# A change to a kernel

A Trainium2 kernel in raw Bass. Each change is traced through the code before it is run; then its result is given, and at the end why.

## The inputs

From the reference program:

~~~python
D_MODEL = 1024
BATCH = 1
SEQ = 256
DEPTH = 1
DEC_BATCH = 8
DEC_SEQ = 8
PAST_LEN = 2048
PAGE_SIZE = 128
MIX_WIDTH = D_MODEL
POOL_WIDTH = MIX_WIDTH // 2
GMLP_WIDTH = MIX_WIDTH - POOL_WIDTH
POOL_WINDOWS = (2, 4, 8, 16)
N_POOL_GROUPS = len(POOL_WINDOWS)
POOL_GROUP = POOL_WIDTH // N_POOL_GROUPS
POOL_HIST = max(POOL_WINDOWS) - 1
CHUNK = 128
N_GMLP_HEADS = 4
GMLP_HEAD = GMLP_WIDTH // N_GMLP_HEADS
IN_WIDTH = POOL_WIDTH + 2 * GMLP_WIDTH
N_EXPERT_GROUPS = 4
EXPERTS_PER_GROUP = 8
N_EXPERTS = N_EXPERT_GROUPS * EXPERTS_PER_GROUP
TOP_K_INNER = 2
D_EXPERT = D_MODEL // 2
PLE_DIM = 256
EPS = 1e-6
kernel_name = 'hybrid_pool_gmlp_hmoe_decode_step'
_drawn_inputs = setup_inputs
def setup_inputs(seed: int = 0) -> dict:
    key = jax.random.key(seed)
    ks = jax.random.split(key, 32)
    f = jnp.float32
    nrm = lambda k, shape, s: jax.random.normal(k, shape, f) * s
    gain = lambda k, shape: 1.0 + 0.05 * jax.random.normal(k, shape, f)
    return {
        'x_prompt': nrm(ks[0], (BATCH, SEQ, D_MODEL), 1.0),
        'x_sample': nrm(ks[1], (DEC_BATCH, DEC_SEQ, D_MODEL), 1.0),
        'state_pool': nrm(ks[2], (DEPTH, DEC_BATCH, POOL_HIST, POOL_WIDTH), 0.5),
        'p_prompt': nrm(ks[3], (DEPTH, BATCH, SEQ, PLE_DIM), 1.0),
        'p_sample': nrm(ks[4], (DEPTH, DEC_BATCH, DEC_SEQ, PLE_DIM), 1.0),
        'g_mix': gain(ks[5], (DEPTH, D_MODEL)),
        'w_in': nrm(ks[6], (DEPTH, D_MODEL, IN_WIDTH), D_MODEL ** -0.5),
        'w_pool': nrm(ks[7], (DEPTH, N_POOL_GROUPS, POOL_GROUP, POOL_GROUP), POOL_GROUP ** -0.5),
        'pool_scale': gain(ks[8], (DEPTH, POOL_WIDTH)),
        'g_v': gain(ks[9], (DEPTH, GMLP_WIDTH)),
        'b_v': nrm(ks[10], (DEPTH, GMLP_WIDTH), 0.02),
        'w_spatial': nrm(ks[11], (DEPTH, N_GMLP_HEADS, CHUNK, CHUNK), CHUNK ** -0.5),
        'b_spatial': gain(ks[12], (DEPTH, N_GMLP_HEADS, CHUNK)),
        'w_out': nrm(ks[13], (DEPTH, MIX_WIDTH, D_MODEL), MIX_WIDTH ** -0.5),
        'g_ffn': gain(ks[14], (DEPTH, D_MODEL)),
        'w_rg': nrm(ks[15], (DEPTH, D_MODEL, N_EXPERT_GROUPS), D_MODEL ** -0.5),
        'b_rg': nrm(ks[16], (DEPTH, N_EXPERT_GROUPS), 0.01),
        'w_re': nrm(ks[17], (DEPTH, D_MODEL, N_EXPERTS), D_MODEL ** -0.5),
        'b_re': nrm(ks[18], (DEPTH, N_EXPERTS), 0.01),
        'w_eg': nrm(ks[19], (DEPTH, N_EXPERTS, D_MODEL, D_EXPERT), D_MODEL ** -0.5),
        'w_eu': nrm(ks[20], (DEPTH, N_EXPERTS, D_MODEL, D_EXPERT), D_MODEL ** -0.5),
        'w_ed': nrm(ks[21], (DEPTH, N_EXPERTS, D_EXPERT, D_MODEL), D_EXPERT ** -0.5),
        'w_ple': nrm(ks[22], (DEPTH, PLE_DIM, D_MODEL), PLE_DIM ** -0.5),
        'g_ple': gain(ks[23], (DEPTH, D_MODEL)),
        'w_ple_gate': nrm(ks[24], (DEPTH, D_MODEL, D_MODEL), D_MODEL ** -0.5),
        'g_final': gain(ks[25], (D_MODEL,)),
    }
def setup_inputs(seed=0):
    import zlib
    import numpy as np
    out = dict(_drawn_inputs(seed))
    spreads = {}
    factors = {'b_v': 2.726, 'b_rg': 4.766, 'b_re': 5.126, 'g_ple': 7.73}
    for name, (base, spread) in spreads.items():
        noise = np.random.default_rng([zlib.crc32(name.encode()), seed]).standard_normal(out[name].shape)
        drawn = base * np.exp(spread * noise) if base else spread * noise
        out[name] = __import__('jax').numpy.asarray(drawn.astype(out[name].dtype))
    for name, factor in factors.items():
        out[name] = (out[name] * factor).astype(out[name].dtype)
    return out
~~~

## The kernel

This version passes the check below. Parts that the changes do not touch are left out, as marked.

~~~python
from contextlib import ExitStack
import numpy as np
import concourse.bass as bass
from concourse import mybir
from concourse.alu_op_type import AluOpType as ALU
ACT = mybir.ActivationFunctionType
AX = mybir.AxisListType
F32 = mybir.dt.float32
F32R = mybir.dt.float32r
BF16 = mybir.dt.bfloat16
I32 = mybir.dt.int32
U32 = mybir.dt.uint32
P = 128
D = 1024
KC = D // P
SEQ, DEC_B, DEC_L = 256, 8, 8
NS = DEC_B * DEC_L
NT = SEQ + NS
TILES = 3
ROWS = [P, P, NS]
W = 512
# ... lines 22 to 26 left out
NE = 32
# ... lines 28 to 30 left out
SLOTS = 48
PASSES = -(-NT // SLOTS)
HALF = 64
SPREAD = 3
ODD_END = HALF + SLOTS
PAIRS = NE // 2
RING = 6
BLOCK = 512
MBLOCKS = 8
UBLOCKS = 4
# ... lines 41 to 44 left out
ROUNDS = PAIRS + 1
# ... lines 46 to 58 left out
def build(nc, x_prompt, x_sample, state_pool, p_prompt, p_sample, g_mix, w_in, w_pool, pool_scale,
# ... lines 60 to 63 left out
    with ctx:
        ctx.enter_context(nc.allow_non_contiguous_dma(reason="small transposed weights"))
        def sem(name):
            return ctx.enter_context(nc.semaphore(name))
        hn_rows = nc.dram_tensor("hn_rows", (NT, D), F32, kind="Internal").ap()
# ... lines 69 to 86 left out
        xg = sb("xg", [P, D])
        ident = sb("ident", [P, P])
        fold = sb("fold", [P, SLOTS])
# ... lines 90 to 95 left out
        e_pair = sb("e_pair", [P, PAIRS])
        row_in = sb("row_in", [P, PAIRS + 1], I32)
        row_out = sb("row_out", [P, 2, PAIRS + 1], I32)
        cur = sb("cur", [P, 3], I32)
# ... lines 100 to 116 left out
        with ExitStack() as experts:
# ... lines 118 to 121 left out
            xr = sb("xr", [P, KC, 2, 2, HALF], F32R, experts)
            xz = sb("xz", [P, 2, P], F32, experts)
# ... lines 124 to 126 left out
            sg = sb("sg", [P, 4, SLOTS], F32, experts)
# ... lines 128 to 164 left out
        h_half = xg[0:NS, 0:BLOCK]
# ... lines 166 to 200 left out
        top_u, g_u = take_t(8).bitcast(U32), take_t(8).bitcast(U32)
# ... lines 202 to 205 left out
        r_a, r_b = (em.rearrange("p t e -> p (t e)")[:, n * PAIRS:(n + 1) * PAIRS] for n in range(2))
        taken[0] += taken[0] % 2
        before, ones_b = low_ones[:, 0, :], low_ones[:, 1, :]
        tok_f = cols[:, 68:68 + 2 * TILES].rearrange("p (t c) -> p t c", t=TILES)
        ps = ctx.enter_context(nc.psum_tensor("ps", [P, 8, 512], F32))
        p_gu, p_t, p_y, p_x = ps[:, 0:2, :], ps[:, 2, :], ps[:, 3:5, :], ps[:, 5:7, :]
        p_last = p_x
        IDX, FIRST_IDX, LOGITS, LOGIT_ROWS, PLACES = 7, 4, 6, 7, 5
        p_t = p_t[:, 0:2 * 4 * SLOTS].rearrange("p (g j s) -> p g j s", g=2, j=4)
# ... lines 215 to 218 left out
            return slice(half * NS, half * NS + NS) if t == TILES - 1 else slice(0, P)
        def halves_by_chunk(t):
            order = [(half, k) for half in range(2) for k in range(KC)]
            return sorted(order, key=lambda x: x[1]) if t == TILES - 1 else order
        x_in = [sem(f"x_in{t}") for t in range(TILES)]
        g_row_in, p_in, small_in, row_in_s = sem("g_row_in"), sem("p_in"), sem("small_in"), sem("bias_in")
        setup_in, wpl_in, rt_in = sem("setup_in"), sem("w_pool_in"), sem("w_router_in")
        g_mix_in, g_ffn_in = sem("g_mix_in"), sem("g_ffn_in")
        wv_in, wa_in, wu_in = [sem(f"w_v_in{c}") for c in range(2)], sem("w_a_in"), sem("w_u_in")
        wo_in = [sem(f"w_out_in{c}") for c in range(2)]
        gvb_in, bd_in = sem("gvb_in"), sem("bd_in")
        ple_in, last_in = sem("w_ple_in"), sem("last_half_in")
        raw_in = [sem(f"raw_in{s}") for s in range(RING)]
        second_in = sem("second_in")
        ident_s, const_s, pool_c = sem("ident_ready"), sem("consts_ready"), sem("pool_chain")
        ws_masked, bd_ready = sem("ws_masked"), sem("bd_ready")
        vec_c, pass_c = sem("vector_chain"), sem("pass_chain")
        sq, ms, rt_s = sem("squares_summed"), sem("mean_squares"), sem("roots")
        diag_s, rB_s, rB_f = sem("root_diagonals"), sem("root_rows"), sem("root_rows_copied")
        rt_g = sem("router_weights_gained")
        normed, nT_s, nT_f = sem("rows_normed"), sem("normed_transposed"), sem("transposes_copied")
        pT_s, pT_f, ple_s, ple_f = sem("p_transposed"), sem("pT_copied"), sem("ple_done"), sem("ple_copied")
        ht_s, set_s = sem("hist_in_transposed"), sem("spatial_weights_transposed")
        hist_f, wsp_f = sem("hist_copied"), sem("spatial_weights_copied")
        a_s, a_f, v_s, v_f, u_s, u_m, u_f = (sem(n) for n in (
            "a_done", "a_copied", "v_done", "v_gelu", "u_done", "u_scaled", "u_gelu"))
        v_ms, v_rt, v_n, v_out = sem("v_variance"), sem("v_root"), sem("v_normed"), sem("v_stored")
        hst_s, hst_f, hst_out = sem("hist_transposed"), sem("hist_rows_copied"), sem("hist_stored")
        pooled, pl_s, pl_f = sem("pooled"), sem("pool_mixed"), sem("pool_scaled")
        sp_s, sp_f, wo_s, h_s = sem("spatial_done"), sem("gated"), sem("w_out_done"), sem("h_ready")
        b_in, lg_f, rinv_s = sem("router_bias_in"), sem("logits_read"), sem("inverse_roots")
        wo3_s, hg_row_s = sem("w_out_low_chunks_done"), sem("last_rows_gained")
        hn_out, hist_kept = sem("hn_stored"), sem("hist_kept")
        lg_s, ge_s, e2_s, memb_s, pos_s = (sem(n) for n in (
            "logits_done", "group_exp", "second_exp", "members_ready", "places_done"))
        ex_in, ex2_in = sem("group_shifted"), sem("second_shifted")
        iota_s, sel_r, idx_s, rows_r, most_r = (sem(n) for n in (
            "slot_numbers", "selection_ready", "slots_picked", "slot_rows_ready", "most_ready"))
        pads, turns = sem("pads_zeroed"), sem("pool_turns")
        pass_done, scattered = sem("pass_done"), sem("all_scattered")
        hi_ready, lo_ready, unit_done = sem("hi_ready"), sem("lo_ready"), sem("unit_done")
        gu_copied, t_done, silu_done, h_step, hr_ready = (sem(n) for n in (
            "gate_up_copied", "gate_up_transposed", "silu_done", "hidden_step", "hidden_ready"))
        y_copied, y_added = sem("y_copied"), sem("y_added")
# ... lines 263 to 268 stand in the diff
            "rows_zeroed", "weights_placed", "weights_turned", "weights_copied"))
        half_y, half_a, mixed_s = sem("half_y_copied"), sem("half_y_added"), sem("last_pair_mixed")
        passes_s, more_in, more_s, more_w = (sem(n) for n in (
            "passes_done", "more_rows_in", "more_rows_added", "last_weights_again"))
        turn_again, gain_again, more_c = sem("turned_again"), sem("gained_again"), sem("more_chain")
        moe_in = [[sem(f"moe_in{t}_{c}") for c in range(2)] for t in range(TILES)]
        gate_in, gl_in, gc_in = sem("gate_in"), sem("last_gain_in"), sem("gate_gain_in")
        h2_s, sq2, ms2, rt2, hg_s = (sem(n) for n in (
            "moe_added", "squares2", "mean_squares2", "roots2", "last_gained"))
        tr2, cp2, gt_s, sig_s, h3_s, y_s, out_s = (sem(n) for n in (
            "transposed2", "copied2", "gate_done", "sigmoid_done", "h_final", "y_ready", "y_stored"))
        block = ctx.enter_context(nc.Block())
        def load_busiest(eng):
            eng.wait_ge(most_r, 1)
            return eng.value_load(most[0:1, 0:1], min_val=0, max_val=NT)
        def over_pass(eng, one_pass, before_more, after_more):
            busiest = one_pass(0)
            with eng.If(busiest > SLOTS):
                before_more()
                with eng.Fori(1, PASSES) as q:
                    with eng.If(busiest > q * SLOTS):
                        one_pass(q)
                after_more()
        def over_rounds(eng, q, step):
            step(q * ROUNDS, 0, q, True, False)
            if isinstance(q, int):
                step(q * ROUNDS + 1, 1, q, False, False)
            with eng.Fori(2 if isinstance(q, int) else 1, PAIRS) as i:
                step(q * ROUNDS + i, i, q, False, False)
            busiest = load_busiest(eng) if isinstance(q, int) else None
            step(q * ROUNDS + PAIRS, PAIRS, q, False, True)
            return busiest
        def nothing():
            pass
        def scattered_by(q, m):
            return (m if isinstance(q, int) else m - 1) * 16
        def has(u, first, last):
            down_b = u // 2 == 2
            return down_b if last else not (first and down_b)
        def counted(u, first, last):
            return {(True, False, 3): 3, (False, True, 4): 5, (False, True, 5): 7}.get((first, last, u), 1)
        def wait_for_buffer(eng, n, u, last, size):
            if last:
# ... lines 312 to 316 left out
        def _(sp):
# ... lines 318 to 346 left out
            def load_slots(n, i, slots, last=False):
                for slot in slots:
                    sp.wait_ge(unit_done, (n - 1) * UNITS + 2 * slot + 2)
                    kind, of_b = ((0, 0), (1, 0), (2, -1), (0, 1), (1, 1), (2, 0))[slot]
                    src = expert_w[kind][bass.ds(i * 2 + of_b, 1), :, :].rearrange("o p n -> (o p) n")
                    if last:
                        cut = UBLOCKS * BLOCK
                        sp.dma_start(ring[:, slot, 0:cut], src[:, 0:cut]).then_inc(raw_in[slot], 16)
                        sp.dma_start(ring[:, slot, cut:], src[:, cut:]).then_inc(last_in, 16)
                    else:
                        sp.dma_start(ring[:, slot, :], src).then_inc(raw_in[slot], 16)
# ... lines 358 to 366 left out
            def store_hn(t):
                sp.wait_ge(normed, t + 1)
                sp.dma_start(hn_rows[t * P:t * P + ROWS[t], :], hn_row[t]).then_inc(hn_out, 16)
            def first_pair():
                for slot, tenant, count, kind, e in ((1, v_s, TILES, 1, 0), (0, a_s, NG, 0, 0),
# ... lines 372 to 375 left out
                    if slot == 0:
                        store_mixer()
                        sp.wait_ge(const_s, 3)
                        for rows in (moe_rows, more_rows):
                            sp.dma_start(rows.rearrange("(j p) d -> p j d", p=P),
                                         xg[:, :].unsqueeze(1).to_broadcast([P, 2 * NT // P, D])).then_inc(zeroed, 16)
# ... lines 382 to 386 left out
            def one_pass(q):
# ... lines 388 to 399 left out
                with sp.Fori(2 if isinstance(q, int) else 1, PAIRS - 1) as i:
                    load_slots(n + i, i, (3, 4, 5))
                    load_slots(n + i + 1, i + 1, (0, 1, 2))
                load_slots(n + PAIRS - 1, PAIRS - 1, (3, 4, 5))
                busiest = load_busiest(sp) if isinstance(q, int) else None
                load_slots(n + PAIRS, PAIRS, (2,), last=True)
                if isinstance(q, int):
                    sp.wait_ge(unit_done, UNITS * (PAIRS - 1) + 4)
                    for e in range(2):
                        sp.wait_ge(y_scat[e], 16 * (PAIRS - 1))
# ... lines 410 to 416 left out
            def load_gate(s, done):
                sp.wait_ge(unit_done, UNITS * (PAIRS - 1) + 2 * (3 + s) + 2)
                sp.dma_start(ring[:, 3 + s, :], w_gate_v[:, 4 * D * s:4 * D * (s + 1)]).then_inc(done, 16)
            def load_gain(done):
                sp.wait_ge(unit_done, UNITS * PAIRS)
# ... lines 422 to 445 left out
            for half in range(2):
                cut = slice(half * BLOCK, (half + 1) * BLOCK)
                sp.wait_ge(y_s, TILES + half)
                sp.dma_start(y_rows[LAST_ORDER[-1]][:, cut], ple[:, LAST_ORDER[-1], cut]).then_inc(out_s, 16)
# ... lines 450 to 454 left out
        def _(pool):
# ... lines 456 to 462 left out
                pool.dma_start(bd_raw[DEC_L * b:DEC_L * (b + 1), :, DEC_L * b:DEC_L * (b + 1)],
                               w_spatial[0].rearrange("h t s -> t h s")[0:DEC_L, :, 0:DEC_L]).then_inc(bd_in, 16)
            link(nc.gpsimd.memset(fold[:, :], 0.0))
            for base in (0, -HALF):
                link(nc.gpsimd.affine_select(out=fold[:, :], in_=fold[:, :], compare_op=ALU.not_equal,
                                             fill=1.0, base=base, pattern=[[-1, SLOTS]],
                                             channel_multiplier=1))
            link(nc.gpsimd.memset(xg[:, :], 0.0))
            link(nc.gpsimd.iota(e_row[:, :], [[1, NE]], base=0, channel_multiplier=0,
                                allow_small_or_imprecise_dtypes=True))
            for e in range(2):
                link(nc.gpsimd.iota(e_pair[e * HALF:(e + 1) * HALF, :], [[2, PAIRS]], base=e, channel_multiplier=0,
                                    allow_small_or_imprecise_dtypes=True))
            link(nc.gpsimd.iota(up_n, [[1, 16]], base=1, channel_multiplier=0,
                                allow_small_or_imprecise_dtypes=True))
            nc.gpsimd.memset(row_in[:, :], EMPTY).then_inc(const_s, 1)
            nc.gpsimd.memset(row_out[:, :, :], EMPTY).then_inc(const_s, 1)
            pool.wait_ge(wsp_f, 2)
            nc.gpsimd.affine_select(out=bd, in_=bd, compare_op=ALU.is_ge, fill=0.0, base=0,
                                    pattern=[[0, NG], [1, NS]], channel_multiplier=-1).then_inc(bd_ready, 1)
            nc.gpsimd.affine_select(out=wsT[:, :, :], in_=wsT[:, :, :], compare_op=ALU.is_ge, fill=0.0,
                                    base=0, pattern=[[0, NG], [1, P]],
                                    channel_multiplier=-1).then_inc(ws_masked, 1)
            pool.wait_ge(pooled, NG + 1)
            pool.wait_ge(hst_s, 1)
            link(nc.gpsimd.memset(ones_b, 1.0))
            link(nc.gpsimd.iota(tok_f[:, :, 0], [[0, TILES]], base=0, channel_multiplier=1,
                                allow_small_or_imprecise_dtypes=True))
            link(nc.gpsimd.iota(tok_f[:, :, 1], [[P, TILES]], base=-EMPTY, channel_multiplier=0,
                                allow_small_or_imprecise_dtypes=True))
            link(nc.gpsimd.tensor_copy(tok[:, :, 0:2], tok_f))
            nc.gpsimd.affine_select(out=before, in_=ones_b, compare_op=ALU.is_gt, fill=0.0, base=0,
                                    pattern=[[1, P]], channel_multiplier=-1).then_inc(const_s, 1)
            def slot_numbers():
                nc.gpsimd.iota(slot_no[:, 0:SLOTS], [[1, SLOTS // SPREAD], [SLOTS // SPREAD, SPREAD]], base=0,
                               channel_multiplier=0, allow_small_or_imprecise_dtypes=True)
                nc.gpsimd.memset(slot_no[:, SLOTS:HALF], -NOWHERE).then_inc(iota_s, 1)
            def gather(x, i, q):
                need(pool, x_done, x)
                pool.sem_inc(turns, 1)
                nc.gpsimd.tensor_copy(cur[:, 0:1], row_in[:, bass.ds(i, 1)]).then_inc(cur_in, 1)
                pool.wait_ge(cur_in, q * PAIRS + i)
                pool.sem_inc(turns, 1)
# ... lines 506 to 513 stand in the diff
                copies = 2 * (m if isinstance(q, int) else m - 1)
                for e in range(2):
                    mine = slice(e * HALF, e * HALF + SLOTS)
                    need(pool, y_scat[e], scattered_by(q, m))
                    pool.sem_inc(turns, 1)
                    nc.gpsimd.tensor_copy(cur[0:SLOTS, 1 + e:2 + e],
                                          row_out[0:SLOTS, e, bass.ds(i, 1)]).then_inc(cur_out, 1)
                    pool.wait_ge(cur_out, copies + e + 1)
                    pool.wait_ge(y_added, m * 2 + e + 1)
                    pool.sem_inc(turns, 1)
                    nc.gpsimd.indirect_dma_start(
                        rows, bass.IndirectOffsetOnAxis(cur[0:SLOTS, 1 + e:2 + e].bitcast(U32), 0), yo[mine, :], None,
                        bounds_check=2 * NT - 1, oob_is_err=False).then_inc(y_scat[e], 16)
            def step(n, i, q, first, last):
                if first:
                    pool.wait_ge(rows_r, 2 * q + 2)
                    pool.sem_inc(turns, 1)
                if not last:
                    gather(n + 1, i + 1, q)
                if not first and not (last and isinstance(q, int)):
                    scatter(q, q * PAIRS + i - 1, i - 1)
            def zero(*bufs):
                for buf in bufs:
                    for c in range(buf.shape[1]):
                        last = nc.gpsimd.memset(buf[:, c], 0.0)
                last.then_inc(pads, 1)
            def one_pass(q):
                if isinstance(q, int):
                    t = TILES - 1
                    pool.wait_ge(h_s, TILES)
                    nc.gpsimd.tensor_tensor(hn_by_k[t], h[0:ROWS[t], t, :].rearrange("p (q k) -> p q k", k=KC),
                                            g_row[0:ROWS[t]].rearrange("p (q k) -> p q k", k=KC),
                                            ALU.mult).then_inc(hg_row_s, 1)
                    pool.wait_ge(lg_s, TILES)
                    pool.wait_ge(lg_f, TILES)
                slot_numbers()
                pool.wait_ge(hn_out, 16 * TILES)
                pool.wait_ge(zeroed, 32)
                need(pool, x_done, q * ROUNDS)
                pool.wait_ge(rows_r, 2 * q + 1)
                pool.sem_inc(turns, 1)
                gather_rows()
                if isinstance(q, int):
                    zero(xr[:, :, :, :, SLOTS:HALF].bitcast(F32), xz[:, :, SLOTS:P],
                         h32[:, :, SLOTS:P], hr[:, :, :, SLOTS:HALF].bitcast(F32))
                busiest = over_rounds(pool, q, step)
                for e in range(2):
                    pool.wait_ge(y_scat[e], (q + 1) * (16 * PAIRS) - 16)
# ... lines 562 to 569 left out
        def _(pe):
# ... lines 571 to 736 left out
            def pick_slots(q, n):
                bank, pairs_n = ((FIRST_IDX, 1), (IDX, PAIRS))[n]
                pe.wait_ge(sel_r, 2 * q + n + 1)
                for i in range(pairs_n):
                    for t in range(TILES):
                        both = sel[:, t, 2 * i:2 * i + 2, :].rearrange("p e s -> p (e s)")
                        last = mm(ps[:, bank, 3 * i:3 * i + 3], both, tok[:, t, :],
                                  start=t == 0, stop=t == TILES - 1)
                last.then_inc(idx_s, 1)
            def turn_x(x):
                pe.wait_ge(x_gath, (x + 1) * 16)
                for k in range(KC):
                    last = tr(p_x[:, k // 4, (k % 4) * P:(k % 4) * P + ODD_END],
                              xg[0:ODD_END, k * P:(k + 1) * P])
                last.then_inc(x_done, 1)
            def multiply(n, u, first, last):
                pe.wait_ge(lo_ready, n * UNITS + u + 1)
                slot, e, down = u // 2, u // 6, u % 6 >= 4
                for b in range(UBLOCKS):
                    blk = (u % 2) * UBLOCKS + b
                    if down:
                        out, z = (p_last if last else p_y)[:, blk % 2, :], h32[:, blk // 2, :]
                        parts = hr[:, blk // 2, :, :].rearrange("p a s -> p (a s)")
                        begin, end = blk < 2, blk >= MBLOCKS - 2
                    else:
                        out, z = p_gu[:, slot % 3, :], xz[:, e, :]
                        parts = xr[:, blk, e, :, :].rearrange("p a s -> p (a s)")
                        begin, end = blk == 0, blk == MBLOCKS - 1
                    cut = slice(b * BLOCK, (b + 1) * BLOCK)
                    if b < SPLITS[u % 2]:
                        mm(out, parts, hi(u)[:, cut], start=begin, stop=False)
                        done = mm(out, parts, lo(n, u)[:, cut], start=False, stop=end)
                    else:
                        done = mm(out, z, raw(n, u)[:, cut], start=begin, stop=end)
                done.then_inc(unit_done, counted(u, first, last))
            def turn_hidden(x):
                if isinstance(x, int) and x == 0:
                    pe.wait_ge(ple_f, 6)
                pe.wait_ge(gu_copied, 2 * x + 2)
                need(pe, hr_ready, x)
                for c in range(2):
                    for j in range(4):
                        done = mm(p_t[:, c, j, :], gu[:, c, j, :], fold[:, :], start=True, stop=True)
                done.then_inc(t_done, 1)
            def step(n, i, q, first, last):
# ... lines 782 to 787 stand in the diff
                    if u == 4:
                        pe.wait_ge(hr_ready, x)
                        if not last:
                            pe.wait_ge(y_added, x - 1)
                    if u == 10:
                        turn_x(n + 1)
                        pe.wait_ge(hr_ready, x + 1)
                        need(pe, y_added, x)
                    if isinstance(n, int) and n == 0 and u == 2:
                        turn_weights()
                    if not last and u == 6:
                        turn_hidden(x)
                    multiply(n, u, first, last)
                if not last:
                    turn_hidden(x + 1)
            def one_pass(q):
                pick_slots(q, 0)
                if isinstance(q, int):
                    ple_product(3)
                    ple_product(4)
                    pe.wait_ge(most_r, 1)
                turn_x(q * ROUNDS)
                pick_slots(q, 1)
                if isinstance(q, int):
                    ple_product(5)
                pe.wait_ge(pads, 1)
                busiest = over_rounds(pe, q, step)
                if isinstance(q, int):
                    keep_warm(1, 7)
                    mix_last(0, 0)
                    mix_last(0, 1)
                    mix_last(1, 0)
                    turn_rows(0).then_inc(tr2, 1)
                    mix_last(1, 1)
                    mix_last(2, 0)
                    mix_last(2, 1)
                    pe.wait_ge(gate_in, 32)
                    pe.wait_ge(cp2, 1)
                    gate_products(0, FIRST_GATE).then_inc(gate_begun, 1)
                return busiest
            def turn_weights():
                pe.wait_ge(rows_r, 2)
                pe.wait_ge(comb_r, 1)
# ... lines 831 to 833 left out
            def mix_last(n, half):
                t = LAST_ORDER[n]
                if half == 0:
                    pe.wait_ge(y_added, 2 * PAIRS - 1)
                    pe.wait_ge(half_a, 1)
                else:
                    pe.wait_ge(y_added, 2 * PAIRS)
                mm(ps[0:ROWS[t], 2 * t + half, :], comb[0:ODD_END, t * P:t * P + ROWS[t]],
                   xg[0:ODD_END, half * BLOCK:(half + 1) * BLOCK], start=True, stop=True).then_inc(mixed_s, 1)
# ... lines 843 to 877 left out
        def _(act):
            acti = nc.scalar.activation
            def square(t, r, col, s_sq, junk):
                acti(junk, h[0:r, t, :], ACT.Square,
# ... lines 882 to 884 left out
            acti(stat[0:1, 13, 0:1], stat[0:1, 14, 0:1], ACT.Sqrt)
# ... lines 886 to 889 left out
            acti(stat[:, 2, :], stat[:, 1, :], ACT.Sqrt).then_inc(rt_s, 1)
# ... lines 891 to 895 left out
            for t, r in enumerate(ROWS):
# ... lines 897 to 899 left out
                for half in range(2 if t == TILES - 1 else 1):
                    cut = slice(half * W // 2, half * W // 2 + W // 2) if t == TILES - 1 else slice(0, W)
                    rows_t = at_half(t, half)
                    last = acti(vt[0:r, t, cut], ps[rows_t, t, cut], ACT.Gelu_apprx_tanh,
                                scale=stat[rows_t, 3, t:t + 1])
                last.then_inc(v_f, 1)
                if t == 0:
                    act.wait_ge(rB_s, 1)
                    acti(root_row, ps[:, ROOT_ROW, 0:NT], ACT.Copy).then_inc(rB_f, 1)
            act.wait_ge(set_s, 1)
            acti(wsT[:, :, :], ps[:, 3, :].rearrange("p (h t) -> p h t", h=NG), ACT.Copy).then_inc(wsp_f, 1)
            act.wait_ge(v_ms, 3)
            acti(stat[:, 6, :], stat[:, 5, :], ACT.Sqrt).then_inc(v_rt, 1)
            act.wait_ge(set_s, 2)
            acti(bd, ps[0:NS, 1, 0:NG * NS].rearrange("p (h t) -> p h t", h=NG), ACT.Copy).then_inc(wsp_f, 1)
            def gelu_u(g):
                act.wait_ge(u_m, g + 1)
                acti(mixT[:, NG + g, :], mixT[:, NG + g, :], ACT.Gelu_apprx_tanh).then_inc(u_f, 1)
            for g in range(NG - 1):
                gelu_u(g)
            act.wait_ge(small_in, 16)
            for g in range(NG):
                act.wait_ge(pl_s, g + 1)
                acti(mixT[:, g, :], ps[:, mix_bank[g], 0:NT], ACT.Copy, scale=psc[:, g:g + 1]).then_inc(pl_f, 1)
            gelu_u(NG - 1)
            acti(stat[0:1, 13, 0:1], stat[0:1, 14, 0:1], ACT.Sqrt)
            for t, r in enumerate(ROWS):
                if t == TILES - 1:
                    act.wait_ge(wo_s, TILES)
                    act.wait_ge(zeroed, 32)
                    acti(h_half, ps[at_half(t, 1), h_bank[t] + 1, :], ACT.Copy).then_inc(half_f, 1)
                act.wait_ge(h_s, t + 1)
                square(t, r, 8, sq, ext_flat[0:r, 0:D])
                act.wait_ge(ms, 1 + t + 1)
                acti(stat[0:r, 10, t:t + 1], stat[0:r, 9, t:t + 1], ACT.Sqrt).then_inc(rt_s, 1)
            act.wait_ge(hg_row_s, 1)
            act.wait_ge(rinv_s, 1)
            acti(hn_row[t], hn_row[t], ACT.Copy, scale=stat[0:r, 11, t:t + 1]).then_inc(normed, 1)
            act.wait_ge(ex_in, 1)
            acti(grp_w[:, :, :], grp_x[:, :, :], ACT.Exp).then_inc(ge_s, 1)
            act.wait_ge(ex2_in, 1)
            acti(e_2[:, :, :], m_t[:, :, :], ACT.Exp).then_inc(e2_s, 1)
            def copy_ple(n):
                t, half = n // 2, n % 2
                act.wait_ge(ple_s, n + 1)
                acti(ple[0:ROWS[t], t, half * BLOCK:(half + 1) * BLOCK], ps[0:ROWS[t], ple_bank[n], :],
# ... lines 946 to 951 stand in the diff
                                ACT.Copy)
                last.then_inc(xhi_done, 1)
            def copy_last_y(e, units, y):
                act.wait_ge(unit_done, units)
                mine, other = e * HALF, (1 - e) * HALF
                for half in range(2):
                    acti(xg[mine:mine + HALF, half * BLOCK:(half + 1) * BLOCK], y[other:other + HALF, half, :],
                         ACT.Copy).then_inc((half_y, y_copied)[half], 1)
            def copy_y(q, m, e, units, y):
                act.wait_ge(unit_done, units)
                need(act, y_scat[e], scattered_by(q, m))
                mine, other = e * HALF, (1 - e) * HALF
                acti(yo[mine:mine + HALF, :].rearrange("p (b n) -> p b n", b=2),
                     y[other:other + HALF, :, :], ACT.Copy).then_inc(y_copied, 1)
            def high_w(n, i, q, u, first, last):
                if u % 2 == 0:
                    if u == 0 and in_second(n, u):
                        act.wait_ge(second_in, 16)
                    else:
                        other_place = u == 4 or (u == 0 and not (isinstance(n, int) and n == 0))
                        act.wait_ge(raw_in[u // 2], (q * PAIRS + i) * 16 + (0 if other_place else 16))
                elif last:
                    act.wait_ge(last_in, q * 16 + 16)
                wait_for_buffer(act, n, u, last, HI_RING)
                acti(hi(u), raw(n, u)[:, 0:split(u)], ACT.Copy).then_inc(hi_ready, counted(u, first, last))
            def copy_gu(n, x, u):
                c = (u % 6) // 2
                act.wait_ge(unit_done, n * UNITS + u + 1)
                if c == 0:
                    need(act, t_done, x)
                acti(gu[:, c, :, :].rearrange("p j q -> p q j"),
                     p_gu[:, c, :].rearrange("p (q j) -> p q j", j=4), ACT.Copy).then_inc(gu_copied, 1)
            def silu(x):
                act.wait_ge(t_done, x + 1)
                need(act, hr_ready, x)
                acti(sg[:, :, :], p_t[:, 0], ACT.Silu).then_inc(silu_done, 1)
            def step(n, i, q, first, last):
                x = (q * PAIRS + i) * 2
                def high(*units):
                    for u in units:
                        high_w(n, i, q, u, first, last)
                if not (first or last):
                    high(0)
                if not first:
                    copy_gu(n - 1, x - 1, 9)
                if last:
                    high(4, 5)
                if isinstance(n, int) and n == 0:
# ... lines 1000 to 1015 left out
                    acti(comb[:, :], ps[:, IDX, 0:NT], ACT.Copy).then_inc(comb_f, 1)
# ... lines 1017 to 1023 left out
                elif not first:
                    copy_y(q, q * PAIRS + i - 1, 0, (n - 1) * UNITS + 12, p_y)
# ... lines 1026 to 1042 left out
                elif not first:
                    copy_y(q, q * PAIRS + i - 1, 1, n * UNITS + 6, p_last if last else p_y)
# ... lines 1045 to 1057 left out
            for n, t in enumerate(LAST_ORDER):
                r = ROWS[t]
                act.wait_ge(h2_s, n + 1)
                acti(junk2[0:r, t, :], h[0:r, t, :], ACT.Square,
                     accum_out=stat[0:r, 0, t:t + 1]).then_inc(sq2, 1)
                act.wait_ge(ms2, n + 1)
                acti(stat[0:r, 2, t:t + 1], stat[0:r, 1, t:t + 1], ACT.Sqrt).then_inc(rt2, 1)
            def square_half(n, t, half):
                r, cut = ROWS[t], slice(half * BLOCK, (half + 1) * BLOCK)
                act.wait_ge(h3_s, 2 * n + half + 1)
                acti(ext_flat[0:r, cut], h[0:r, t, cut], ACT.Square,
                     accum_out=stat[0:r, 8 + 4 * half, t:t + 1]).then_inc(sq2, 1)
            for n, t in enumerate(LAST_ORDER):
                r = ROWS[t]
                act.wait_ge(scale2, n + 1)
                for half in range(2):
                    act.wait_ge(gt_s, 2 * n + half + 1)
                    rows_t = at_half(t, half)
                    acti(sig[t][0:r, half * BLOCK:(half + 1) * BLOCK], ps[rows_t, 2 * t + half, :], ACT.Sigmoid,
# ... lines 1077 to 1079 left out
                if n < TILES - 1:
                    acti(stat[0:1, 13, t:t + 1], stat[0:1, 14, t:t + 1], ACT.Sqrt)
                    act.wait_ge(h3_s, 2 * n + 2)
                    acti(ext_flat[0:r, 0:D], h[0:r, t, :], ACT.Square,
                         accum_out=stat[0:r, 8, t:t + 1]).then_inc(sq2, 1)
                else:
                    acti(stat[0:1, 13, t:t + 1], stat[0:1, 14, t:t + 1], ACT.Sqrt)
                    square_half(n, t, 1)
                act.wait_ge(ms2, TILES + n + 1)
                acti(stat[0:r, 10, t:t + 1], stat[0:r, 9, t:t + 1], ACT.Sqrt).then_inc(rt2, 1)
        @block.vector
        def _(dve):
# ... lines 1092 to 1102 left out
            for t, r in enumerate(ROWS):
# ... lines 1104 to 1107 left out
                out, src = turned(t, r, 4 + 2 * (t % 2))
                V.tensor_tensor(out, src, g_mix_col.unsqueeze(2).to_broadcast([P, KC, r]), ALU.mult).then_inc(nT_f, 1)
# ... lines 1110 to 1128 left out
            def v_norm(t):
                r = ROWS[t]
                link(V.tensor_scalar(vt[0:r, t, :], vt[0:r, t, :], mv[0:r, t, 0:1], stat[0:r, 7, t:t + 1],
                                     ALU.subtract, ALU.mult))
# ... lines 1133 to 1163 left out
            src = ext
            for w in range(NG):
                d, dst = 1 << w, win[:, w % 2]
                a = 2 * d - 1
                link(V.tensor_tensor(dst[:, w:NG, a:EXT], src[:, w:NG, a:EXT], src[:, w:NG, a - d:EXT - d],
                                     ALU.add))
                src = dst
            def pool_group(g):
                s = win[:, g % 2, g, :]
                V.scalar_tensor_tensor(out=mixT[:, g, 0:SEQ], in0=s[:, HIST:EXT_S], scalar=1.0 / (2 << g),
                                       in1=zp[:, g, :], op0=ALU.mult, op1=ALU.subtract)
                link(V.scalar_tensor_tensor(
                    out=mixT[:, g, SEQ:NT].rearrange("p (b l) -> p b l", b=DEC_B),
                    in0=s[:, EXT_S:EXT].rearrange("p (b n) -> p b n", b=DEC_B)[:, :, HIST:EXT_B],
                    scalar=1.0 / (2 << g), in1=zs[:, g, :, HIST:EXT_B], op0=ALU.mult, op1=ALU.subtract))
                link(V.tensor_tensor(mixT[:, g, 0:16], s[:, HIST:HIST + 16], inv_n[:, g, :], ALU.mult))
                V.tensor_tensor(mixT[:, g, 0:16], mixT[:, g, 0:16], zp[:, g, 0:16],
                                ALU.subtract).then_inc(pooled, 1)
# ... lines 1182 to 1240 left out
            def copy_turned(t):
                dve.wait_ge(nT_s, TILES + t + 1)
                out, src = turned(t, ROWS[t], hn_bank[t])
                V.tensor_copy(out, src).then_inc(nT_f, 1)
# ... lines 1245 to 1285 left out
            V.tensor_tensor(grp_x, grp[:, :, 0:NG], bc(top[:, :, 0:1], NG), ALU.subtract).then_inc(ex_in, 1)
# ... lines 1287 to 1299 left out
            V.tensor_tensor(m_t, top[:, :, 1:2], top[:, :, 0:1], ALU.subtract).then_inc(ex2_in, 1)
# ... lines 1301 to 1319 left out
            def first_slots(q, step):
                dve.wait_ge(iota_s, q + 1)
                step(V.tensor_copy(place_b, place[:, :, :].unsqueeze(3).to_broadcast([P, TILES, NE, 2])))
                choose(0, 1)
                dve.wait_ge(idx_s, 2 * q + 1)
                step(V.tensor_scalar(r_a[:, 0:1], ps[:, FIRST_IDX, 0:1], float(EMPTY), None, ALU.add))
                V.tensor_tensor(cur[:, 0:1], r_a[:, 0:1], ps[:, FIRST_IDX, 1:2], ALU.add).then_inc(rows_r, 1)
            def all_slots(q, step):
                dve.wait_ge(idx_s, 2 * q + 2)
                out = ps[:, IDX, 0:3 * PAIRS].rearrange("p (i c) -> p i c", c=3)
                step(V.tensor_scalar(r_a, out[:, :, 0], float(EMPTY), None, ALU.add))
                step(V.tensor_tensor(r_a, r_a, out[:, :, 1], ALU.add))
                step(V.tensor_tensor(r_b, out[:, :, 2], e_pair[:, :], ALU.is_equal))
                V.tensor_copy(row_in[:, 0:PAIRS], r_a)
                for e in range(2):
                    mine = slice(e * HALF, e * HALF + SLOTS)
                    last = V.scalar_tensor_tensor(out=row_out[0:SLOTS, e, 0:PAIRS], in0=r_b[mine], scalar=float(NT),
                                                  in1=r_a[mine], op0=ALU.mult, op1=ALU.add)
                last.then_inc(rows_r, 1)
            first_slots(0, link)
            link(V.tensor_reduce(m_1[:, 0, :], ps[:, PLACES, TILES * NE:(TILES + 1) * NE], AX.X, ALU.max))
            V.tensor_copy(most[:, :], m_1[:, 0, :]).then_inc(most_r, 1)
            dve.wait_ge(most_r, 1)
            dve.wait_ge(ge_s, 1)
            link(V.tensor_reduce(s_g, grp_w, AX.X, ALU.add))
            dve.wait_ge(e2_s, 1)
            link(V.tensor_scalar(m_1, e_2, 1.0, None, ALU.add))
            link(V.tensor_tensor(m_1, m_1, s_g, ALU.mult))
            link(V.reciprocal(cw[:, 0, :], m_1.rearrange("p t o -> p (t o)")))
            link(V.tensor_tensor(cw[:, 1, :], cw[:, 0, :], e_2.rearrange("p t o -> p (t o)"), ALU.mult))
            def place_weights():
                n = 2 * PAIRS - 2
                for c, (out, one_hot) in enumerate(((both_w, oh1), (part_w, oh2))):
                    last = V.tensor_tensor(out, one_hot[:, :, n:n + 2],
                                           cw[:, c, :].unsqueeze(2).to_broadcast([P, TILES, 2]), ALU.mult)
                link(last)
                link(V.tensor_tensor(both_w, both_w, part_w, ALU.add))
                dve.wait_ge(sel_r, 2)
                for t in range(TILES):
                    last = V.tensor_tensor(comb_t[t].rearrange("p (e s) -> p e s", e=2), sel[:, t, n:n + 2, :],
                                           both_w[:, t, :].unsqueeze(2).to_broadcast([P, 2, HALF]), ALU.mult)
                last.then_inc(comb_r, 1)
            def low_x(x):
                dve.wait_ge(xhi_done, x + 1)
# ... lines 1364 to 1372 stand in the diff
                mine = slice(e * HALF, (e + 1) * HALF)
                y = yo[mine, :].rearrange("p (b n) -> p b n", b=2)
                V.tensor_tensor(y, out[mine, :, :], y, ALU.add).then_inc(y_added, 1)
            def add_last_y(e, out):
                mine = slice(e * HALF, (e + 1) * HALF)
                for half in range(2):
                    cut = slice(half * BLOCK, (half + 1) * BLOCK)
                    if half == 0:
                        dve.wait_ge(half_y, e + 1)
                    else:
                        dve.wait_ge(y_copied, 2 * PAIRS - 1 + e)
                    ins = V.tensor_tensor(xg[mine, cut], out[mine, half, :], xg[mine, cut], ALU.add)
                    if half == 0 and e == 1:
                        ins.then_inc(half_a, 1)
                    elif half == 1:
                        ins.then_inc(y_added, 1)
            def low_w(n, u, first, last):
                dve.wait_ge(hi_ready, n * UNITS + u + 1)
                V.tensor_tensor(lo(n, u), raw(n, u)[:, 0:split(u)], hi(u).bitcast(F32),
                                ALU.subtract).then_inc(lo_ready, counted(u, first, last))
            def hidden(x, units):
                dve.wait_ge(silu_done, x + 1)
                need(dve, unit_done, units)
                V.tensor_tensor(h32[:, :, 0:SLOTS], sg[:, :, :], p_t[:, 1], ALU.mult).then_inc(h_step, 1)
                dve.wait_ge(h_step, x * 2 + 1)
                V.tensor_copy(hr[:, :, 0, 0:SLOTS], h32[:, :, 0:SLOTS]).then_inc(h_step, 1)
                dve.wait_ge(h_step, x * 2 + 2)
                V.tensor_tensor(hr[:, :, 1, 0:SLOTS], h32[:, :, 0:SLOTS],
                                hr[:, :, 0, 0:SLOTS].bitcast(F32), ALU.subtract).then_inc(hr_ready, 1)
            def step(n, i, q, first, last):
                x = (q * PAIRS + i) * 2
                def low(*units):
                    for u in units:
                        low_w(n, u, first, last)
                if isinstance(n, int) and n == 0:
                    dve.wait_ge(v_out, 16)
                    dve.wait_ge(wo_s, 3)
                    dve.wait_ge(normed, 3)
                    choose(1, PAIRS)
                    low(0)
                    low_x(0)
                    low(1)
                    all_slots(0, link)
                    place_weights()
                    low(2)
                elif not last:
                    low(0)
                    low_x(q * PAIRS + i)
# ... lines 1421 to 1446 left out
            def one_pass(q):
                if not isinstance(q, int):
# ... lines 1449 to 1454 left out
                    step_q(V.tensor_scalar(place[:, :, :], place[:, :, :], float(-SLOTS), None, ALU.add))
                    first_slots(q, step_q)
                    choose(1, PAIRS)
# ... lines 1458 to 1480 left out
            def add_mixed_last(n):
                t = LAST_ORDER[n]
                r = ROWS[t]
                for half in range(2):
                    cut = slice(half * BLOCK, (half + 1) * BLOCK)
                    dve.wait_ge(mixed_s, 2 * n + half + 1)
                    last = V.tensor_tensor(h[0:r, t, cut], h[0:r, t, cut], ps[0:r, 2 * t + half, :], ALU.add)
# ... lines 1488 to 1530 left out
            for n, t in enumerate(LAST_ORDER):
                r = ROWS[t]
                for half in range(2):
                    cut = slice(half * BLOCK, (half + 1) * BLOCK)
                    dve.wait_ge(sig_s, 2 * n + half + 1)
                    link(V.tensor_tensor(ple[0:r, t, cut], ple[0:r, t, cut], sig[t][0:r, cut], ALU.mult))
                    V.tensor_tensor(h[0:r, t, cut], h[0:r, t, cut], ple[0:r, t, cut], ALU.add).then_inc(h3_s, 1)
                    if n == TILES - 1:
                        dve.wait_ge(h3_s, 2 * n + half + 1)
                        V.tensor_tensor(ple[:, t, cut], h[:, t, cut], g_last[:, cut], ALU.mult).then_inc(hg_s, 1)
# ... lines 1541 to 1548 left out
                else:
# ... lines 1550 to 1556 left out
                    for half in range(2):
                        cut = slice(half * BLOCK, (half + 1) * BLOCK)
                        V.tensor_scalar(ple[:, t, cut], ple[:, t, cut], stat[:, 11, t:t + 1], None,
# ... lines 1560 to 1579 left out
~~~

## The check

Each version is built for the chip and then run in the instruction-level simulator with its race detector on. The run must end, and the outputs must be finite and agree with the reference within bounds. A version can fail by a data race, a semaphore race, a deadlock, NaN or inf, wrong values, a read of memory that it has not written, or a refusal by the build. The simulator fills memory that was never written with NaN and refuses most reads of bytes that still belong to an earlier tile.

## Change 1, to the kernel above

~~~diff
--- before.py
+++ after.py
@@ -263,6 +263,7 @@
         y_scat = [sem(f"y{e}_scattered") for e in range(2)]
         cur_in, cur_out, x_gath = sem("gather_rows_set"), sem("scatter_rows_set"), sem("x_gathered")
         x_done, xhi_done, xr_ready = sem("x_transposed"), sem("x_high"), sem("x_ready")
+        xz_ready = sem("x_whole_ready")
         scale2, half_f = sem("gate_scale"), sem("half_copied")
         gate_begun = sem("first_gate_chunks_done")
         zeroed, comb_r, comb_s, comb_f = (sem(n) for n in (
@@ -506,8 +507,8 @@
                 gather_rows()
             def gather_rows():
                 nc.gpsimd.indirect_dma_start(
-                    xg[0:ODD_END, :], None, hn_rows,
-                    bass.IndirectOffsetOnAxis(cur[0:ODD_END, 0:1].bitcast(U32), 0),
+                    xg[:, :], None, hn_rows,
+                    bass.IndirectOffsetOnAxis(cur[:, 0:1].bitcast(U32), 0),
                     bounds_check=NT - 1, oob_is_err=False).then_inc(x_gath, 16)
             def scatter(q, m, i):
                 rows = moe_rows if isinstance(q, int) else more_rows
@@ -782,6 +783,7 @@
                 x = (q * PAIRS + i) * 2
                 if not last:
                     pe.wait_ge(xr_ready, q * PAIRS + i + 1)
+                    pe.wait_ge(xz_ready, q * PAIRS + i + 1)
                 for u in range(UNITS):
                     if not has(u, first, last):
                         continue
@@ -946,6 +948,8 @@
                      ACT.Copy).then_inc(ple_f, 1)
             def high_x(n):
                 act.wait_ge(x_done, n + 1)
+                acti(xz[:, :, 0:SLOTS], p_x[:, (KC - 1) // 4, (KC - 1) % 4 * P:].rearrange(
+                    "p (e s) -> p e s", e=2)[:, :, 0:SLOTS], ACT.Copy).then_inc(xz_ready, 1)
                 for e in range(2):
                     last = acti(xr[:, :, e, 0, 0:SLOTS],
                                 p_x.rearrange("p b (k s) -> p (b k) s", s=P)[:, :, e * HALF:e * HALF + SLOTS],
@@ -1364,9 +1368,8 @@
                 src = p_x.rearrange("p b (k s) -> p (b k) s", s=P)
                 for e in range(2):
                     cut = slice(e * HALF, e * HALF + SLOTS)
-                    V.tensor_tensor(xr[:, :, e, 1, 0:SLOTS], src[:, :, cut],
-                                    xr[:, :, e, 0, 0:SLOTS].bitcast(F32), ALU.subtract)
-                    last = V.tensor_copy(xz[:, e, 0:SLOTS], src[:, KC - 1, cut])
+                    last = V.tensor_tensor(xr[:, :, e, 1, 0:SLOTS], src[:, :, cut],
+                                           xr[:, :, e, 0, 0:SLOTS].bitcast(F32), ALU.subtract)
                 last.then_inc(xr_ready, 1)
             def add_y(x, e, out):
                 dve.wait_ge(y_copied, x + 1)
~~~

### Trace

1. The diff, in order.
 - A new semaphore `xz_ready`.
 - `gather_rows`: destination `xg[0:112]` becomes `xg[:, :]`, and offsets `cur[0:112, 0:1]` become `cur[:, 0:1]`.
 - PE `step`: an added `pe.wait_ge(xz_ready, q * PAIRS + i + 1)` when not last.
 - ACT `high_x`: a Copy of chunk 7 of `p_x` (PSUM bank 6) into `xz[:, :, 0:SLOTS]`, incrementing `xz_ready`, placed ahead of the two `xr` copies.
 - DVE `low_x`: its `tensor_copy` into `xz` goes, and `xr_ready` now hangs on the second subtraction.

2. Semaphore budget. The printed `sem(...)` calls come to roughly 155. The Trainium skill (overview) gives 256 per core, of which some are reserved; one more likely fits.

3. Offsets of partitions 112 to 127: who writes them? For the first gather, `V.tensor_tensor(cur[:, 0:1], r_a[:, 0:1], ps[:, FIRST_IDX, 1:2], ALU.add)` writes all 128. Its PSUM input comes from `mm(ps[:, bank, ...], both, ...)`, where `both` is 2*64 = 128 columns, so 128 rows are written. For later gathers, `tensor_copy(cur[:, 0:1], row_in[:, bass.ds(i, 1)])` is full height; `row_in` is memset to EMPTY and its columns 0..15 are rewritten by `V.tensor_copy(row_in[:, 0:PAIRS], r_a)`, full height. Column 16 stays EMPTY for the gather at n = 15. No unwritten offset is read.

4. Are those offsets in bounds? Slots 48 to 63 have `slot_no` = -NOWHERE, so the selection is zero and the sum stays at EMPTY. That is what rows 48 to 63, already inside 0:112, carry in the same way, dropped by `bounds_check=NT - 1, oob_is_err=False`. Rows 112 to 127 behave alike. Even a stray row there would not reach the arithmetic: `turn_x` transposes `xg[0:ODD_END]` and `mix_last` contracts `xg[0:ODD_END]`.

5. Does the wider destination meet a new accessor of `xg[112:128]`? The accessors are the Pool memset, the zeroing DMAs reading `xg[:, :]`, `copy_last_y` and `add_last_y` on rows 64:128. The first gather follows `pool.wait_ge(zeroed, 32)`, and the memset precedes those DMAs through `const_s`. The two last-pair instructions already overlap rows 64:112, so whatever orders them against the old gather orders the same instructions against the new one. The gather at n = 15 finishes before `turn_x(16)` via `x_gath` >= 17*16; PE then runs u = 10, 11 and the last step, and the last-pair copies wait for units after that turn. The read of `cur` is closed by `need(pool, x_done, x)` before each rewrite in `gather`, and by `dve.wait_ge(idx_s, 2 * q + 1)` before DVE's rewrite in `first_slots`. Closed.

6. Shape and contents of the ACT operand. `(KC - 1) // 4` = 1 and `(KC - 1) % 4 * P` = 384. `p_x[:, 1, 384:]` is [128, 128]; split as e = 2, s = 64 and cut to 48 gives columns 384..431 and 448..495. The removed source was `src[:, 7, e*64 : e*64+48]`, with the (b k) index 7 being bank 1, k 3: the same bytes. `turn_x` writes 112 columns of each chunk, 384..495, so both ranges are written. Output is [128, 2, 48] fp32 in SBUF. ScalarE may read PSUM; the values are fp32 in and out, so the plain copy carries the same numbers.

7. Can ACT overwrite `xz` while PE still reads the previous pair? `xz` is read only by gate and up units u = 0..3 and 6..9. PE runs `turn_x(n + 1)` at u == 10, ahead of `multiply(10)`, which uses `hr`. The Trainium skill (TensorE page) states that matmuls start and complete in program order, so `x_done` at n + 2 implies units 0..9 of step n have completed. ACT's write follows `act.wait_ge(x_done, n + 1)` for its own n. For pair 1, `x_done` >= 2 comes from the turn in step 0 after unit 9. At a pass change, `turn_x(17)` follows step 16, which has only units 4 and 5. The hazard closes.

8. Counts. `low_x` waits for `xhi_done` >= x + 1 with x = q*16 + i, and the passing code has one `xhi_done` increment per `high_x`; so `high_x` runs 16 times per pass. `xz_ready` gets the same one increment per call. PE waits 1 at n = 0, 9 at i = 8, 16 at i = 15, and 17 for i = 0 of pass 1 (x_done there needs 18, met by `turn_x(17)`). The last step has neither wait. Only ACT increments and nothing clears it, so no foreign increment can meet the wait.

9. Deadlock? `high_x(n)` needs only `x_done`, produced in step n - 1 or, for a pass's first pair, by `turn_x(q * ROUNDS)` ahead of the steps. PE's old wait on `xr_ready` already needs the whole of `high_x`, since DVE waits on `xhi_done`. The extra wait adds no new dependency direction.

10. PSUM bank 6 conflict between ACT and DVE? The added read sits ahead of the copies, and ScalarE is a strict FIFO; `xhi_done` is on the last copy, and DVE reads only after it. Against PE, `turn_x(n + 1)` follows both the `xz_ready` and `xr_ready` waits of step n. Between pairs, DVE's read of pair n ends before `xr_ready`, hence before the next `turn_x` and the next ACT read.

11. What did the removed DVE copy carry? Its increment moved to the e = 1 subtraction, and the e = 0 one precedes it on the same FIFO queue. PE now gets `xz` through its own wait. No DVE wait was removed.

12. First write of `xz`: could it land on a mixer tenant earlier than before? DVE's old write at n = 0 stood behind `v_out`, `wo_s` and `normed` waits. ACT now stands behind `x_done` >= 1, hence behind Pool's gather and its waits for `hn_out` 48, `zeroed` 32, `lg_s`, `lg_f` and `rows_r` 1. Only `v_out` is not visibly in that chain. Pool zeroes `xz[:, :, SLOTS:P]` at the same point with no printed `v_out` wait, and ACT writes `xr` from the same allocation stack there. The layout lines are left out; nothing printed places v's stored source under `xz`.

13. Pads: Pool writes columns 48..127 of `xz`, ACT 0..47, disjoint, and `pe.wait_ge(pads, 1)` precedes the products.

14. Weighing: offsets, source columns, counts and bank order all close. The riskiest new access is ACT's write of `xz` against PE's earlier reads, closed by `turn_x(n + 1)` standing after unit 9 and by `act.wait_ge(x_done, n + 1)`. The residue is the unseen overlay at the first write. The forecast is a pass.

Verdict before the run: it passes the check (chance of passing: 90 in 100).

### Result

The version passed the check. It also gave the right result on a Trainium2 chip.

## Why change 1 passed

A near version failed with a data race:

~~~text
PsumBankConflict: PSUM bank conflict (core 0): DVE READ(ps) and the earlier Activation READ(ps) both use PSUM bank 6, partitions 0-31, and nothing orders them: the earlier instruction is Activation instruction #48 and engine DVE is only synchronized with Activation instructions through #47.
Prior Instruction I-2344 : ACT Activation out=[dt.float32@xz_set:[[256, 128], [128, 2], [1, 48]]] in=[dt.float32@ps_set+3456:[[4096, 128], [64, 2], [1, 48]], 0, 1, 0] func=ActivationFunctionType.Copy  update:S[x_whole_ready]++1
[cut]
~~~

From that version to this one:

~~~diff
--- before.py
+++ after.py
@@ -949,4 +949,6 @@
             def high_x(n):
                 act.wait_ge(x_done, n + 1)
+                acti(xz[:, :, 0:SLOTS], p_x[:, (KC - 1) // 4, (KC - 1) % 4 * P:].rearrange(
+                    "p (e s) -> p e s", e=2)[:, :, 0:SLOTS], ACT.Copy).then_inc(xz_ready, 1)
                 for e in range(2):
                     last = acti(xr[:, :, e, 0, 0:SLOTS],
@@ -954,6 +956,4 @@
                                 ACT.Copy)
                 last.then_inc(xhi_done, 1)
-                acti(xz[:, :, 0:SLOTS], p_x[:, (KC - 1) // 4, (KC - 1) % 4 * P:].rearrange(
-                    "p (e s) -> p e s", e=2)[:, :, 0:SLOTS], ACT.Copy).then_inc(xz_ready, 1)
             def copy_last_y(e, units, y):
                 act.wait_ge(unit_done, units)
~~~

The weakest place is PSUM bank 6. `p_x` is `ps[:, 5:7, :]`, so chunk 7 sits in bank 6 from column 384; the message's `ps_set+3456` is 6*512 + 384. Moving the `xz` copy to ACT adds an ACT read of a bank that DVE's `low_x` also reads. DVE's only printed gate in `low_x` is `dve.wait_ge(xhi_done, x + 1)`.

Here the `xz` copy comes before both `xr` copies, and `last.then_inc(xhi_done, 1)` is on the second of them. ScalarE is a strict FIFO by the Trainium skill, and that increment fires on completion, so it covers the earlier read.

In the near version the same copy stood after that increment. DVE was synchronized with ACT "only through #47", while the `xz` copy was #48, updating `x_whole_ready`, which only PE awaits. DVE could then read bank 6 beside it.

The deciding rule comes from both the message and the Trainium skill's PSUM page: two engines must be ordered on one bank and quadrant, reads against reads included.

The other new hazard is ACT overwriting `xz` under PE. It is closed because `turn_x(n + 1)` is issued at `u == 10`, after unit 9, the last reader of `xz`, and `high_x` waits on `x_done`. PE's new `xz_ready` wait covers the opposite direction.

The trace in hindsight. The forecast was right. Step 10 decided it: the added read sits ahead of the copies, `xhi_done` is on the last copy, and DVE reads only after it. The near version shows exactly what that placement prevents. Step 7 closed the reuse of `xz` against units 0 to 9.

Step 4 rested partly on `choose`, whose lines are left out, and step 12 on the left-out layout under `xz`. The pass finds no fault from either in the simulated run, and the chip run also gave the right result.

To carry over. When a PSUM read moves to another engine, check that the semaphore the next engine awaits is incremented by a compute instruction or a drain at or after that read on the strict-FIFO queue. Do this even when both engines only read the bank.
